# A change to a kernel

A Trainium2 kernel in Tile. Each change is traced through the code before it is run; then its result is given, and at the end why.

## The inputs

From the reference program:

~~~python
D_MODEL = 1024
BATCH = 1
SEQ = 1024
DEPTH = 2
N_MIXERS = 2
CONV_WIDTH = 3
HEAD_DIM = 64
N_Q_HEADS = D_MODEL // HEAD_DIM
N_KV_HEADS = 4
GROUP = N_Q_HEADS // N_KV_HEADS
WINDOW = 128
BLOCK = 128
D_FF = ((8 * D_MODEL // 3 + 255) // 256) * 256
QKV_WIDTH = (N_Q_HEADS + 2 * N_KV_HEADS) * HEAD_DIM
N_CONV_LAYERS = (DEPTH + 1) // 2
N_ATTN_LAYERS = DEPTH // 2
EPS = 1e-6
kernel_name = "hybrid_shortconv_swa_sink_alibi_swiglu"
_drawn_inputs = setup_inputs
def setup_inputs(seed: int = 0) -> dict:
    key = jax.random.key(seed)
    ks = jax.random.split(key, 14)
    f32 = jnp.float32
    d = D_MODEL
    def w(k, shape, fan_in):
        return jax.random.normal(k, shape, f32) * (fan_in ** -0.5)
    return {
        "x": jax.random.normal(ks[0], (BATCH, SEQ, d), f32),
        "conv_w_in": w(ks[1], (N_CONV_LAYERS, d, 3 * d), d),
        "conv_w": w(ks[2], (N_CONV_LAYERS, CONV_WIDTH, d), CONV_WIDTH),
        "conv_w_out": w(ks[3], (N_CONV_LAYERS, d, d), d),
        "attn_w_qkv": w(ks[4], (N_ATTN_LAYERS, d, QKV_WIDTH), d),
        "attn_q_gain": 1.0 + 0.05 * jax.random.normal(ks[5], (N_ATTN_LAYERS, HEAD_DIM), f32),
        "attn_k_gain": 1.0 + 0.05 * jax.random.normal(ks[6], (N_ATTN_LAYERS, HEAD_DIM), f32),
        "attn_sinks": 0.5 * jax.random.normal(ks[7], (N_ATTN_LAYERS, N_Q_HEADS), f32),
        "attn_w_o": w(ks[8], (N_ATTN_LAYERS, N_Q_HEADS * HEAD_DIM, d), N_Q_HEADS * HEAD_DIM),
        "norm_mixer": 1.0 + 0.05 * jax.random.normal(ks[9], (DEPTH, d), f32),
        "norm_ffn": 1.0 + 0.05 * jax.random.normal(ks[10], (DEPTH, d), f32),
        "ffn_w_gate_up": w(ks[11], (DEPTH, d, 2 * D_FF), d),
        "ffn_w_down": w(ks[12], (DEPTH, D_FF, d), D_FF),
    }
def setup_inputs(seed=0):
    import zlib
    import numpy as np
    out = dict(_drawn_inputs(seed))
    spreads = {}
    factors = {'attn_q_gain': 6.288, 'attn_k_gain': 6.275, 'attn_sinks': 200.0}
    for name, (base, spread) in spreads.items():
        noise = np.random.default_rng([zlib.crc32(name.encode()), seed]).standard_normal(out[name].shape)
        drawn = base * np.exp(spread * noise) if base else spread * noise
        out[name] = __import__('jax').numpy.asarray(drawn.astype(out[name].dtype))
    for name, factor in factors.items():
        out[name] = (out[name] * factor).astype(out[name].dtype)
    return out
~~~

## The kernel

This version passes the check below. Parts that the changes do not touch are left out, as marked.

~~~python
import heapq
from collections import deque
from contextlib import ExitStack
from types import SimpleNamespace
import concourse.bass as bass
import concourse.tile as tile
from concourse import mybir
from concourse._compat import with_exitstack
F32 = mybir.dt.float32
F32R = mybir.dt.float32r
AF = mybir.ActivationFunctionType
ALU = mybir.AluOpType
P = 128
D = 1024
T = 1024
NK = D // P
NB = T // P
HD = 64
NH = 16
DFF = 2816
NF = DFF // P
# ... lines 22 to 24 left out
NKV = 4
# ... lines 26 to 40 left out
GROUP = 4
# ... lines 42 to 48 left out
def trunk_kernel(ctx: ExitStack, tc: tile.TileContext, xT, small, table, w_in, w_out, w_kv, w_q, w_o, w_gu, w_dn, out):
    nc = tc.nc
    sb = ctx.enter_context(tc.tile_pool(name="sb", bufs=1))
    pm = ctx.enter_context(tc.tile_pool(name="pm", bufs=1, space=bass.MemoryType.PSUM))
# ... lines 53 to 55 left out
    def slot(tag, shape=(P, D), dtype=F32, bufs=1):
        uid[0] += 1
        return sb.tile(list(shape), dtype, tag=tag, name=f"{tag}_{uid[0]}", bufs=bufs)
# ... lines 59 to 61 left out
    def open_ends():
# ... lines 63 to 66 left out
        ends["pool"] = ends["stack"].enter_context(
            tc.tile_pool(name=f"pe{uid[0]}", bufs=1, space=bass.MemoryType.PSUM)
# ... lines 69 to 72 left out
    def bank(tag):
# ... lines 74 to 77 left out
        if tag in ("acc0", "acc1"):
            return ends["pool"].tile([P, 512], F32, tag=tag, name=f"{tag}_{uid[0]}", bufs=1)
        return pm.tile([P, 512], F32, tag=tag, name=f"{tag}_{uid[0]}", bufs=1)
    def plain(ap):
        return ap.bitcast(F32)
    class Weights:
        def __init__(self, tags=None):
            self.tags = tags
            self.raw = slot(tags[0]) if tags else slot("WR", bufs=2)
            self.hi = self.lo = None
        def alloc(self):
            if self.tags:
                self.hi, self.lo = (slot(t, dtype=F32R) for t in self.tags[1:])
                return
            self.hi = slot("WH", dtype=F32R, bufs=2)
            self.lo = slot("WL", dtype=F32R, bufs=2)
        def load(self, src, k0, n):
            c = slice(k0 * P, (k0 + n) * P)
            nc.sync.dma_start(self.raw[:, c].rearrange("p (k c) -> p k c", c=P), src)
        def load_pairs(self, src, k0, n):
            c = slice(k0 * P, (k0 + n) * P)
            p = slice(k0 // 2 * P, (k0 + n + 1) // 2 * P)
# ... lines 100 to 103 left out
        def split(self, k0, n, hi_eng, lo_eng):
            c = slice(k0 * P, (k0 + n) * P)
            if self.hi is None:
                self.alloc()
            if hi_eng is act:
                act.copy(self.hi[:, c], self.raw[:, c])
            else:
                hi_eng.tensor_copy(self.hi[:, c], self.raw[:, c])
            lo_eng.tensor_tensor(self.lo[:, c], self.raw[:, c], plain(self.hi)[:, c], ALU.subtract)
    def load_w(src, n, hi_eng=act, lo_eng=dve):
        w = Weights()
        w.load(src, 0, n)
        w.split(0, n, hi_eng, lo_eng)
        return w
    SPARE = ("P0", "P1")
    class Acc:
        def __init__(self, tags=("acc", "acc")):
            self.parts = [(bank(tags[h]), slice(h * 512, h * 512 + 512)) for h in range(len(tags))]
        def half(self, h):
            return self.parts[h][0]
    def product_step(ps, w, xs, k, first, last):
        wh = w.hi[:, k * P : (k + 1) * P]
        wl = w.lo[:, k * P : (k + 1) * P]
        for j in (0, 1):
            for h in (0, 1):
                c = slice(h * 512, h * 512 + 512)
                pe.matmul(ps.half(h), wh, xs[:, j, c], start=first and j == 0, stop=False)
            yield
        for h in (0, 1):
            c = slice(h * 512, h * 512 + 512)
# ... lines 134 to 139 left out
    def product_by_halves(ps, w, operands, n, chunk):
        i = 0
        for k0 in range(0, n, chunk):
            for h in (0, 1):
                c = slice(h * 512, h * 512 + 512)
                if k0 == 0:
                    ps.parts.append((bank("acc"), c))
                for k in range(k0, k0 + chunk):
                    kc = slice(k * P, (k + 1) * P)
                    for j, (wp, xp) in enumerate(((w.hi, 0), (w.hi, 1), (w.lo, 0))):
# ... lines 150 to 169 left out
    for tag in ("WR", "WH", "WL"):
        slot(tag, bufs=2)
# ... lines 172 to 181 left out
    def finish_x(stage, m, first, hi_eng=act, ss_eng=pool, parts=1):
# ... lines 183 to 187 left out
        cs = [slice(i * D // parts, (i + 1) * D // parts) for i in range(parts)]
        for c in cs:
            if hi_eng is act:
# ... lines 191 to 193 left out
        for c in cs:
            dve.scalar_tensor_tensor(xs[:, 1, c], X[m][:, c], g, plain(xs[:, 0, c]), ALU.mult, ALU.subtract)
# ... lines 196 to 198 left out
        else:
            sq = slot(("G2", "G11")[m % 2])
            act.activation(sq, X[m], AF.Square)
            ss_eng.tensor_tensor(state["ss"], state["ss"], sq, ALU.add)
    def rsqrt(y, m, shape):
        t = slot("rs_t", shape, bufs=2)
# ... lines 205 to 208 left out
        dve.tensor_scalar(t, t, -0.5, 1.5, ALU.mult, ALU.add)
        dve.tensor_tensor(y, y, t, ALU.mult)
    def token_r():
        r = slot("r", (P, NB))
        m = slot("rs_m", (P, NB))
        for h in range(2):
            c = slice(h * 4, h * 4 + 4)
# ... lines 216 to 219 left out
    def token_mean(h, m):
# ... lines 221 to 224 left out
        dve.tensor_scalar(m, ps[:, 0:4], 1.0 / D, EPS, ALU.mult, ALU.add)
    def token_r_rows():
        ss = state["ss"]
        one = slot("s0", (P, P), F32R)
        dve.memset(plain(one), 1.0)
        hi, lo = slot("G3", dtype=F32R), slot("G4", dtype=F32R)
        m, t, rb = slot("G2"), slot("G5"), slot("G0")
        for h in range(2):
            c = slice(h * 512, h * 512 + 512)
            act.copy(hi[:, c], ss[:, c])
            dve.tensor_tensor(lo[:, c], ss[:, c], plain(hi)[:, c], ALU.subtract)
            ps = bank(("P2", "P3")[h])
            pe.matmul(ps, one, hi[:, c], start=True, stop=False)
            pe.matmul(ps, one, lo[:, c], start=False, stop=True)
            dve.tensor_scalar(m[:, c], ps, 1.0 / D, EPS, ALU.mult, ALU.add)
# ... lines 240 to 243 left out
            dve.scalar_tensor_tensor(rb[:, c], t[:, c], 1.5, rb[:, c], ALU.add, ALU.mult)
        return rb
    def add_x(m, ps):
        for src, c in ps.parts:
            dve.tensor_tensor(X[m][:, c], src, X[m][:, c], ALU.add)
# ... lines 249 to 256 left out
    def conv_layer():
# ... lines 258 to 263 left out
        def load_parts(k, n):
            load_b(k, n)
            wx.load_pairs(w_in[2 * NK], k, n)
            wc.load_pairs(w_in[NK], k, n)
        def load_x(k, c=slice(0, D)):
# ... lines 269 to 271 left out
        dve.memset(plain(zero), 0.0)
# ... lines 273 to 275 left out
        load_x(0, slice(0, 512))
        load_b(0, 1)
        load_x(0, slice(512, D))
# ... lines 279 to 281 left out
        load_parts(1, 1)
        for k in range(NK):
            if 0 < k < NK - 1:
                load_x(k + 1)
                if k % 2:
                    load_parts(k + 1, 2)
            if k == 4:
                nc.sync.dma_start(cst[:, C_SINK:], small[:, C_SINK:])
            if k < 2 or k % 2 == 0:
                n = 1 if k < 2 else 2
                for w in (wb, wx, wc):
                    w.split(k, n, act, dve)
# ... lines 294 to 300 left out
        for k in range(0, NK, 2):
            wc1.split(k, 2, act, dve)
        line = Line()
        at = line.at
        line.end = -2 * 18 * MM
# ... lines 306 to 310 left out
        def mean():
# ... lines 312 to 316 left out
            dve.tensor_scalar(r["m"], ps[:, 0:NB], 1.0 / D, EPS, ALU.mult, ALU.add)
# ... lines 318 to 348 left out
        in_sums = [tc.dram_tile((4, P, 4 * P), F32, name=f"s0_{u}") for u in range(GROUP)]
        for u in range(GROUP):
            it = {}
            at(-30.0 + u, load_pair, it, f"A{2 + u}", *sources(u))
            at((-9.0, -5.5, 3.5, 6.0)[u], sums_in_place, it, 0, 4)
            at((-6.4, -2.9, 6.1, 8.6)[u], store_sums, it, in_sums[u])
        kept = {name: tc.dram_tile((P, T), F32, name=f"in_{name}") for name in ("b0", "x0", "c0", "c1")}
# ... lines 356 to 369 left out
        def t_sum(out_, a, b):
            dve.tensor_tensor(out_(), a(), b(), ALU.subtract)
        def part(p, odd, h):
            return lambda: X[2 * p + odd][:, halves[h]]
        def t2(p):
            def get():
                if p // 2 not in T2:
                    T2[p // 2] = slot("WL", (P, 2, HALF), bufs=2)
# ... lines 378 to 412 left out
        def taps(j, h, u_of, t):
# ... lines 414 to 419 left out
            def add(s):
                a = max(c.start, s)
                y = Y[j][:, a : c.stop]
                dve.scalar_tensor_tensor(y, u_of()[:, a - s : c.stop - s], w[2 - s], y, ALU.mult, ALU.add)
            at(t, first)
            at(t + 0.8, add, 1)
            at(t + 0.85, add, 2)
# ... lines 427 to 429 left out
        def unit_product(u, k, tag, direct):
# ... lines 431 to 450 left out
            def add(x):
                dve.tensor_tensor(x(), get(), x(), ALU.add)
            s3 = lambda: units[u, "s3"]
            flat = lambda: units[u, "sa"]
            def c22():
                dve.tensor_tensor(s3(), units[u, "b"], s3(), ALU.add)
            if k == 0:
                def f():
                    units[u, "sa"] = slot(sa_tags[u])
                    act.copy(sa(0), get())
                at(t + 0.05, f)
            if k == 1:
                at(t + 0.05, add, lambda: sa(0))
                if kind == "cc" and direct:
                    at(t + 0.8, gate, j, 0, lambda: sa(0))
            if k == 2:
                if direct:
                    at(t + 0.05, lambda: act.copy(sa(1), get()))
                else:
                    at(t + 0.05, add, lambda: sa(1))
            if k == 3 and direct:
                def f():
                    units[u, "s3"] = slot(f"s{u % 2}", (P, HALF))
                    act.copy(s3(), get())
# ... lines 475 to 478 left out
            if k == 3 and not direct:
                at(t + 0.05, add, s3)
                if kind == "bx":
                    at(t + 0.8, lambda: dve.tensor_tensor(sa(1), s3(), sa(1), ALU.mult))
            if k == 5 and not direct:
                def f():
                    if u in (2, 3):
                        units[u, "s3"] = X[2 * u - 2 - 2 * (u == 2)][:, lo_half]
                    else:
                        units[u, "s3"] = slot(f"s{u % 2}", (P, HALF))
                    act.copy(s3(), get())
                at(t + 0.05, f)
                at(t + 0.1, add, lambda: sa(1))
            if k == 6 and not direct:
                at(t + 0.05, lambda: act.copy(sa(1), get()))
            if k == 6 and direct:
                at(t + 0.05, add, lambda: sa(1))
# ... lines 496 to 518 left out
        def unit_weights(u, t):
            it = {}
            srcs = sources(u)
            def load1():
                units[u, "w1"] = slot("WR", (P, 2, 4 * P), bufs=2)
                nc.sync.dma_start(units[u, "w1"], srcs[0])
            def load2():
                units[u, "w2"] = slot("WH", (P, 2, 4 * P), bufs=2)
                nc.sync.dma_start(units[u, "w2"], srcs[1])
            def first():
                a, b = (slot("WL", (P, 2, 4 * P), bufs=2) for _ in range(2))
# ... lines 530 to 556 left out
        def back(name, tag, t):
            def load():
                R[name] = slot(tag)
                nc.sync.dma_start(R[name], kept[name])
            def mult(h):
                dve.tensor_tensor(R[name][:, halves[h]], R[name][:, halves[h]], rows[h], ALU.mult)
            at(t, load)
# ... lines 564 to 569 left out
        back("x0", "X0", t + 41.0)
# ... lines 571 to 578 left out
        def split_z(j, tag, h, t):
            it = {}
            def hi():
                if z[j] is None:
                    z[j] = pair_slot(tag)
                it["steps"] = split_steps(z[j][:, 0, halves[h]], z[j][:, 1, halves[h]], Y[j][:, halves[h]])
                it["steps"][0]()
            at(t, hi)
            at(t + 0.7, lambda: it["steps"][1]())
        def load_again(m, t):
            def load():
                X[m] = slot(f"X{m}")
                load_x(m)
            at(t, load)
# ... lines 593 to 616 left out
            raw_tags=("XS0", "XS1", "XS2", "XS3"),
            extra_tags=("XS6", "XS7"),
            line=line,
            lead_in=lead_in,
            slots=(
                ("XS0", "XS1"),
                ("XS2", "XS3"),
                ("XS4", "XS5"),
                ("A0", "A1"),
                ("XS6", "XS7"),
                ("A2", "A3"),
                ("A4", "A5"),
            ),
        )
        return line, mixer
    xres = [tc.dram_tile((P, T), F32, name=f"xres{m}") for m in range(NK)]
# ... lines 633 to 638 stand in the diff
        def __init__(self):
            self.end = 0.0
            self.parts = []
            self.heap = []
            self.n = 0
        def at(self, t, f, *args):
            self.n += 1
            heapq.heappush(self.heap, (t, self.n, f, args))
        def work(self, n, f, *args):
            self.parts.append((self.end, f, args))
            self.end += n * MM
        def until(self, t):
            while self.heap and self.heap[0][0] <= t + 1e-6:
                _, _, f, args = heapq.heappop(self.heap)
                f(*args)
# ... lines 654 to 657 left out
            self.until(1e9)
    def sums_of(a11, a12, a21, a22, s2, s3, s1, s4):
        return [
            lambda: dve.tensor_tensor(s3, a11, a21, ALU.subtract),
            lambda: dve.tensor_tensor(s2, a22, s3, ALU.subtract),
            lambda: dve.tensor_tensor(s4, a12, s2, ALU.subtract),
            lambda: dve.tensor_tensor(s1, a21, a22, ALU.add),
        ]
    def weight_sums(dst, w1, w2, j0, n, raw_tag, sum_tag, line=None, t=0.0):
        c = slice(j0 * P, (j0 + n) * P)
        it = {}
        def load():
            raw = slot(raw_tag, (P, 2, 2, 2 * P), bufs=2 if raw_tag == "WL" else 1)[:, :, :, 0 : n * P]
            nc.sync.dma_start(raw[:, 0], w1[:, :, c])
            nc.sync.dma_start(raw[:, 1], w2[:, :, c])
            it["raw"] = raw
        def add():
            raw = it["raw"]
            s = it["s"] = slot(sum_tag, (P, 4, 2 * P), bufs=2 if sum_tag == "WL" else 1)[:, :, 0 : n * P]
            for f in sums_of(raw[:, 0, 0], raw[:, 0, 1], raw[:, 1, 0], raw[:, 1, 1], s[:, 3], s[:, 0], s[:, 2], s[:, 1]):
                f()
        def store():
            nc.gpsimd.dma_start(dst[:, :, c].rearrange("s p c -> p s c"), it["s"])
        if line is None:
            load()
            add()
            store()
        else:
            line.at(t, load)
            line.at(t + 7.0, add)
            line.at(t + 9.5, store)
    def load_pair(it, tag, w1, w2):
        it["raw"] = slot(tag, (P, 2, 2, 4 * P))
        for i, w in enumerate((w1, w2)):
            nc.sync.dma_start(it["raw"][:, i], w)
    def sums_in_place(it, i=0, n=2):
        raw = it["raw"]
        a11, a12, a21, a22 = raw[:, 0, 0], raw[:, 0, 1], raw[:, 1, 0], raw[:, 1, 1]
        for o, a, b, op in (
            (a11, a11, a21, ALU.subtract),
            (a21, a21, a22, ALU.add),
            (a22, a22, a11, ALU.subtract),
            (a12, a12, a22, ALU.subtract),
        )[i : i + n]:
            dve.tensor_tensor(o, a, b, op)
    def store_sums(it, dst):
        nc.gpsimd.dma_start(dst.rearrange("s p c -> p s c"), it["raw"].rearrange("p w e c -> p (w e) c"))
    def split_steps(out_hi, out_lo, raw, lo_eng=dve):
        return (
            lambda: act.copy(out_hi, raw),
            lambda: lo_eng.tensor_tensor(out_lo, raw, plain(out_hi), ALU.subtract),
        )
    def scheme(line, ring_tags):
        at = line.at
        units = {}
        def rooms(tags):
            out_ = []
            for tag in tags:
                if tag in ("WH", "WL"):
                    out_.append(lambda tag=tag: (slot(tag, (P, 2, 4 * P), F32R, bufs=2), tag))
# ... lines 718 to 730 left out
        def load_raw(it, src, n):
            raw = slot(("WR", "WH")[raws["n"] % 2], (P, 4 * P), bufs=2)[:, 0 : n * P]
# ... lines 733 to 735 left out
        def split_granule(it, raw_of, n, room, t, lo_eng=dve):
            def hi():
                w, it["tag"] = room()
                it["w"] = w
                raw = raw_of()
                it["steps"] = split_steps(w[:, 0, 0 : n * P], w[:, 1, 0 : n * P], raw, lo_eng)
                it["steps"][0]()
            at(t, hi)
            at(t + 0.8, lambda: it["steps"][1]())
        def granule_work(it, n, ops_of, j, bank_of, start, stop, cut=1):
            for e in range(n):
                last = stop and e == n - 1
                def three(e=e, last=last):
# ... lines 749 to 751 left out
                    c = slice(e * P, (e + 1) * P)
                    parts = cut if last else 1
                    for i in range(parts):
                        q = slice(i * HALF // parts, (i + 1) * HALF // parts)
# ... lines 756 to 759 left out
        def ring_granule(n, ops_of, j, bank_of, start, stop, src=None, raw_of=None, room=None, split=True, lo_eng=dve, cut=1):
            it = {}
            t = line.end
            if src is not None:
                at(t - LEAD - 7.0, load_raw, it, src, n)
                raw_of = lambda: it["raw"]
            if split:
                split_granule(it, raw_of, n, room or ring_room, t - LEAD, lo_eng)
            granule_work(it, n, ops_of, j, bank_of, start, stop, cut)
            if split and room is None:
# ... lines 770 to 777 left out
        return SimpleNamespace(
# ... lines 779 to 788 left out
    def operands_of(line, slots):
        B = {k: [] for k in range(KINDS)}
        def put(k, p, src, t, lo_eng=dve):
            it = {}
            def hi():
                if not B[k]:
                    B[k] = [slot(tag, (P, 2, 2, HALF), F32R) for tag in slots[k]]
                o = B[k][p // 2][:, p % 2]
                it["steps"] = split_steps(o[:, 0, :], o[:, 1, :], src(), lo_eng)
                it["steps"][0]()
            line.at(t, hi)
            line.at(t + 0.9, lambda: it["steps"][1]())
        return B, put
    def channel_mixer(layer, next_stage, src_of, operands, raw_tags, extra_tags, slots, line, lead_in):
        at = line.at
        n_op = NK
        tail = n_op * 3 * MM
        unit = 12 * MM
        tools = scheme(line, [f"G{(3 + i) % RING}" for i in range(RING)])
        units, rooms, ring, ring_room = tools.units, tools.rooms, tools.ring, tools.ring_room
        load_raw, split_granule, granule_work = tools.load_raw, tools.split_granule, tools.granule_work
# ... lines 810 to 835 stand in the diff
            c = slice(h * HALF, h * HALF + HALF)
            if (h, m) not in tails:
                tag = ("P0", "P2", "P1")[m % 3] if layer and h == 0 else "acc"
                tails[h, m] = tail_weights(h, m, line.end), bank_at(("tail", h, m), "x", tag)
            w, get = tails[h, m]
            for k in ks:
                def three(k=k):
                    hi, lo = w()
                    xs = operands[k]
                    ps = get()
                    kc = slice(k * P, (k + 1) * P)
                    pe.matmul(ps, hi[:, kc], xs[:, 0, c], start=k == 0, stop=False, skip_group_check=True)
                    pe.matmul(ps, hi[:, kc], xs[:, 1, c], start=False, stop=False, skip_group_check=True)
                    pe.matmul(ps, lo[:, kc], xs[:, 0, c], start=False, stop=k == n_op - 1, skip_group_check=True)
                line.work(3, three)
        def tail_item(h, m, k0=0):
            c = slice(h * HALF, h * HALF + HALF)
            tail_part(h, m, range(k0, n_op))
            get = tails[h, m][1]
            t = line.end
            def square():
                if layer and h == 0 and m == 0:
                    units["sq"] = slot("A2", (P, 3, HALF))
                if m == 0:
                    state["ss", h] = units["sq"][:, 2] if layer and h == 0 else slot(f"s{h}", (P, HALF))
                    act.activation(state["ss", h], X[m][:, c], AF.Square)
                else:
                    if layer and h == 0:
# ... lines 864 to 867 left out
            at(t + 0.05, lambda: dve.tensor_tensor(X[m][:, c], get(), X[m][:, c], ALU.add))
            at(t + 0.8, square)
            at(t + 0.9, lambda: nc.gpsimd.dma_start(xres[m][:, c], X[m][:, c]))
            if m:
                at(t + 1.6, lambda: dve.tensor_tensor(state["ss", h], state["ss", h], units["sq", h, m], ALU.add))
        B, put = operands_of(line, slots)
        def half_chain(h, t):
# ... lines 875 to 880 left out
            def guess():
                v["m"] = slot("hr_m", (P, NB, 2), bufs=2)[:, 0:4, 0]
                v["r"] = slot("hr_t", (P, NB, 2), bufs=2)[:, 0:4, 0]
                dve.tensor_scalar(v["m"], v["ps"][:, 0:4], 1.0 / D, EPS, ALU.mult, ALU.add)
# ... lines 885 to 893 left out
        def scale(h, m):
            c = slice(h * HALF, h * HALF + HALF)
            g0 = C_GAIN + (1 if layer == 0 else 3) * NK
# ... lines 897 to 900 left out
        for m in range(NK):
            n = first_items.get((0, m), 0)
            begin1 += (n_op - n) * 3 * MM if n < n_op else 0.0
        origin = begin1 - 8 * tail
        begin2 = begin1 + 8 * tail
        for h in (0, 1):
            for m in range(NK):
                if first_items.get((h, m), 0) < n_op:
                    tail_item(h, m, first_items.get((h, m), 0))
        whole = len(raw_tags) == GROUP
        early = {(k, u): {} for k in range(3 if whole else 2) for u in range(GROUP)}
# ... lines 912 to 917 left out
        def load_first(u):
# ... lines 919 to 921 left out
            nc.sync.dma_start(pairs[u]["raw"][:, 0], w_gu[layer, u])
        for u in range(GROUP):
            if whole:
                t = (origin + 4.0, origin + 12.0, begin1 + 1.0, begin1 + 8.0)[u]
                at(t, load_pair, pairs[u], raw_tags[u], w_gu[layer, u], w_gu[layer, NF + u])
                ts = (t + 8.0, t + 10.0, t + 18.0)
                at(t + 12.0, sums_in_place, pairs[u], 0)
                at(t + (15.2 if u == 3 else 14.0), sums_in_place, pairs[u], 2)
                at(t + (16.7 if u == 3 else 15.5), store_sums, pairs[u], first_sums[layer][u])
# ... lines 931 to 933 left out
            for k in range(len(ts)):
                split_granule(early[k, u], lambda u=u, k=k: first_raw(u, k), 4, extra_rooms[u] if k == 2 else ring_room, ts[k])
# ... lines 936 to 950 left out
        def sum_t1(p):
            b11, b12, b21, b22 = t_lo(p)
            dve.tensor_tensor(b11, b12, b11, ALU.subtract)
        def sum_t2(p):
            if p % 2 == 0:
                T2[p // 2] = slot("WL", (P, 2, HALF), bufs=2)
            b11, b12, b21, b22 = t_lo(p)
            dve.tensor_tensor(T2[p // 2][:, p % 2], b22, b11, ALU.subtract)
        def sum_t3(p):
            b11, b12, b21, b22 = t_lo(p)
            dve.tensor_tensor(b12, b22, b12, ALU.subtract)
        def sum_t4(p):
            b11, b12, b21, b22 = t_lo(p)
            dve.tensor_tensor(b21, b21, T2[p // 2][:, p % 2], ALU.subtract)
# ... lines 965 to 989 left out
        def unit_product(u, k, tag, direct):
# ... lines 991 to 994 left out
            if u < GROUP:
                srcs = {0: w_gu[layer, u][:, 0], 1: w_gu[layer, u][:, 1], 4: w_gu[layer, NF + u][:, 1]}
                if (k, u) in early:
                    it = early[k, u]
# ... lines 999 to 1001 left out
                else:
                    src = srcs[k] if k in srcs else first_sums[layer][u][SUMS[k]]
# ... lines 1004 to 1016 left out
                def f():
                    units[u, "sa"] = slot(f"G{8 + u % 4}", (P, 2, HALF))
                    act.copy(sa(0), get())
                at(t + 0.05, f)
            if k == 1:
                at(t + 0.05, lambda: dve.tensor_tensor(sa(0), get(), sa(0), ALU.add))
# ... lines 1023 to 1025 left out
            def c22():
                dve.tensor_tensor(units[u, "s3"], units[u, "b"], units[u, "s3"], ALU.add)
            if k == 3:
                def f():
                    tag = f"s{u % 2}" if u not in (2, 3) else "X0" if u == 2 else "X2"
                    units[u, "s3"] = slot(tag, (P, HALF))
                    act.copy(units[u, "s3"], get())
# ... lines 1033 to 1037 left out
            if k == 4:
                def f():
                    H[u] = slot(("X4", "X6", "X1", "X3")[u % 4])
                    dve.tensor_tensor(H[u][:, lo_half], get(), sa(0), ALU.mult)
                def g():
                    nc.gpsimd.dma_start(hidden[layer][u // 4][u % 2, u // 2 % 2], H[u][:, lo_half])
                at(t + 0.05, f)
                at(t + 0.8, g)
            if k == 6:
                at(t + 0.05, lambda: dve.tensor_tensor(sa(1), get(), sa(1), ALU.add))
                at(t + 0.8, lambda: silu(sa(1)))
                at(t + 1.6, lambda: dve.tensor_tensor(H[u][:, hi_half], units[u, "s3"], sa(1), ALU.mult))
                if u % 2:
                    dst = hidden[layer][u // 4]
                    q = u // 2 % 2
                    tt = {}
                    def f():
                        tt["a"], tt["b"] = slot("X5", (P, 2, HALF)), slot("X7", (P, 2, HALF))
                        he = H[u - 1]
                        dve.tensor_tensor(tt["b"][:, 1], he[:, hi_half], he[:, lo_half], ALU.subtract)
                        dve.tensor_tensor(tt["a"][:, 0], H[u][:, hi_half], tt["b"][:, 1], ALU.subtract)
                    def g():
                        dve.tensor_tensor(tt["a"][:, 1], H[u][:, hi_half], H[u - 1][:, hi_half], ALU.subtract)
                        dve.tensor_tensor(tt["b"][:, 0], H[u][:, lo_half], tt["a"][:, 0], ALU.subtract)
# ... lines 1062 to 1075 left out
        def unit_weights(u, t):
            it = {}
            def load1():
                units[u, "w1"] = slot("WR", (P, 2, 4 * P), bufs=2)
                nc.sync.dma_start(units[u, "w1"], w_gu[layer, u])
            def load2():
                units[u, "w2"] = slot("WH", (P, 2, 4 * P), bufs=2)
                nc.sync.dma_start(units[u, "w2"], w_gu[layer, NF + u])
            def first():
                a, b = (slot("WL", (P, 2, 4 * P), bufs=2) for _ in range(2))
# ... lines 1086 to 1100 left out
        def next_operand(m, h, t):
            c = slice(h * HALF, h * HALF + HALF)
            def hi():
# ... lines 1104 to 1107 left out
            def lo():
                g = cst[:, C_GAIN + next_stage * NK + m : C_GAIN + next_stage * NK + m + 1]
                dve.scalar_tensor_tensor(xs[m][:, 1, c], X[m][:, c], g, plain(xs[m][:, 0, c]), ALU.mult, ALU.subtract)
            at(t, hi)
            at(t + 0.9, lo)
        def down_product(u, k, granules):
            m1, m2 = 2 * u, 2 * u + 1
            srcs = {0: w_dn[layer, m1][:, 0], 1: w_dn[layer, m1][:, 1], 4: w_dn[layer, m2][:, 1]}
            src = srcs[k] if k in srcs else down_sums[layer][u][SUMS[k]]
            name = {1: "d1", 5: "e", 6: "e"}.get(k, "d")
            get = bank_at(u, name, bank_tag(u, k))
            for g in granules:
                n = min(4, PAIRS - 4 * g)
                c = slice(4 * g * P, (4 * g + n) * P)
                last = 4 * g + n == PAIRS
                cut = 2 if next_stage is None and k == KINDS - 1 and u == GROUP - 1 else 1
# ... lines 1124 to 1128 left out
            c = slice(h * HALF, h * HALF + HALF)
            if cut > 1:
                for i, queue in enumerate((nc.sync, nc.scalar)):
                    q = slice(i * HALF // 2, (i + 1) * HALF // 2)
                    f = slice(c.start + q.start, c.start + q.stop)
                    at(t + 0.05, lambda q=q, f=f: dve.tensor_tensor(X[m][:, f], get()[:, q], X[m][:, f], ALU.add))
                    at(t + 0.05, lambda f=f, queue=queue: queue.dma_start(out[m * P : (m + 1) * P, f], X[m][:, f]))
                return
            at(t + 0.05, lambda: dve.tensor_tensor(X[m][:, c], get(), X[m][:, c], ALU.add))
            if k in (0, 2, 3):
                return
            if next_stage is not None:
                at(t + 0.9, lambda: nc.sync.dma_start(xmid[m][:, c], X[m][:, c]))
            if next_stage is None:
# ... lines 1143 to 1145 left out
            def square():
                sq = slot(f"s{h}", (P, HALF)) if first else slot("WL", (P, HALF), bufs=2)
# ... lines 1148 to 1153 left out
            if not first:
                at(t + 1.6, lambda: dve.tensor_tensor(state["ss", h], state["ss", h], units["sq", k, u], ALU.add))
# ... lines 1156 to 1158 left out
        steady_begins = line.end
        steady(GROUP, 0)
        steady(GROUP, 1)
        begin = line.end + 7 * (NF - GROUP) * unit - 2 * unit
        for u in range(GROUP, NF):
            more = u + 1 < NF
            unit_weights(u, line.end)
            for k in (2, 5, 3):
                steady(u, k)
            if more:
                steady(u + 1, 0)
            else:
                down_product(0, 0, [0])
            steady(u, 4)
            if more:
                steady(u, 6)
                steady(u + 1, 1)
            else:
                down_product(1, 0, [0])
                steady(u, 6)
        pieces = [(m, j, min(2, PAIRS - j)) for j in range(0, PAIRS, 2) for m in range(GROUP)]
        step = (begin - 14.0 - steady_begins - 12.0) / len(pieces)
        for i, (m, j, n) in enumerate(pieces):
            weight_sums(
                down_sums[layer][m], w_dn[layer, 2 * m], w_dn[layer, 2 * m + 1], j, n, "X0", "X2", line, steady_begins + 12.0 + step * i
            )
        order = ((0, 1, 2), (5, 3, 4), (6, 0, 1), (2, 4, 5), (3, 6, 0), (1, 2, 4), (5, 3, 6))
        slots2 = [[tag for k in ks for tag in slots[k]] for ks in order]
        down = 3 * PAIRS * MM
        staging = deque(["G10", "G11"])
        at(begin - 5 * unit, staging.append, "G8")
        at(begin + 8.5, staging.append, "G9")
        def load_hidden(k, i, t, t_split):
            n = min(2, PAIRS - 2 * i)
            it = {}
            def load():
                it["tag"] = staging.popleft()
                it["raw"] = slot(it["tag"], (P, 2, HALF))[:, 0:n]
                nc.sync.dma_start(it["raw"], hidden[layer][i][k, 0:n].rearrange("j p c -> p j c"))
            def hi():
                o = HB[k][i] = slot(slots2[k][i], (P, 2, 2, HALF), F32R)
                it["steps"] = split_steps(o[:, 0:n, 0, :], o[:, 0:n, 1, :], it["raw"])
                it["steps"][0]()
            def lo():
                it["steps"][1]()
                staging.append(it["tag"])
            at(t, load)
            at(t_split, hi)
            at(t_split + 1.2, lo)
        for i, d in enumerate((7.6, 7.0, 4.7, 4.2, 3.2, 1.6)):
            load_hidden(0, i, begin - d * unit, begin - (d - 2.2) * unit)
        for k in range(1, KINDS):
            s = begin + GROUP * down * k
            for i in range(SLOTS):
                load_hidden(k, i, s - 26.5 + 4.0 * i, s - 20.0 + 4.0 * i)
        def load_x(m):
            X[m] = slot(f"X{m}")
            nc.sync.dma_start(X[m], xres[m])
        for m, d in ((0, 1.0), (2, 1.5), (1, 2.0), (3, 2.5), (4, 17.0), (6, 20.0), (5, 22.0), (7, 22.5)):
            at(begin + d, load_x, m)
        for g in range(3):
            for u in range(0 if g else 2, GROUP):
                down_product(u, 0, [g])
        assert abs(line.end - begin - GROUP * down) < 1e-3
        for k in range(1, KINDS):
            if k == KINDS - 1 and next_stage is not None:
                t = line.end
                for i, (m, h) in enumerate([(m, 0) for m in range(NK)] + [(m, 1) for m in range(1, NK, 2)]):
# ... lines 1227 to 1233 stand in the diff
                    first_sums[1][u], w_gu[1, u], w_gu[1, NF + u], 2 * (i % 2), 2, "WL", "WL", line, begin + 20.0 + 12.0 * i
                )
        return SimpleNamespace(xs=xs, ring=ring, begin=begin)
    def attention_layer(line, mixer):
        at = line.at
        xs = mixer.xs
        end0 = line.end
        pt_tag, pv_tag = "acc2", "acc3"
        small_mm = 0.42
        small_turn = 0.42
        def prepare():
            act.preload_act_table_set("natural_log_exp_and_others")
            sinks = cst[:, C_SINK : C_SINK + NH]
            dve.tensor_scalar(sinks, sinks, -1.0, None, ALU.mult)
            state["qkg"] = slot("qkg", (P, 1))
# ... lines 1249 to 1253 left out
        def token_r(h):
            c = slice(h * 4, h * 4 + 4)
# ... lines 1256 to 1263 left out
        raw = {}
# ... lines 1265 to 1267 left out
        def split_kv(k):
            src = raw["kv", k // 2][:, k % 2]
            if k < 6:
                room = slot(("WR", "WH", "WL")[k // 2], (P, 2, 2 * NKV * HD), F32R, bufs=2)
            else:
                if k == 6:
                    raw["a2"] = slot("A2", (P, 2, 2, 2 * NKV * HD), F32R)
                room = raw["a2"][:, k - 6]
            WKV[k] = room
            return split_steps(room[:, 0], room[:, 1], src)
# ... lines 1278 to 1280 left out
        def split_q(k):
            if k < 4:
                room = slot(("A3", "A0", "A1", "A4")[k], (P, 2, D), F32R)
                WQ[k] = room[:, 0], room[:, 1]
            else:
                WQ[k] = tuple(slot(f"X{2 * (k - 4) + i}", dtype=F32R) for i in (0, 1))
            return split_steps(WQ[k][0], WQ[k][1], raw["q", k])
        def split_at(t, f, k, d):
            it = {}
            def hi():
                it["s"] = f(k)
                it["s"][0]()
            at(t, hi)
# ... lines 1294 to 1296 left out
        for k, t in enumerate((-13.6, -12.4, -11.2, -10.0, 1.3, 2.7, -4.0, -3.2)):
            split_at(end0 + t, split_kv, k, 0.8)
        for k, t in enumerate((-14.5, -14.4, -11.9, -9.2, -7.2, -4.5, -1.8, 0.2)):
            at(end0 + t, load_q, k)
        for k, t in enumerate((-2.0, -0.9, 0.2, 1.9, 3.9, 5.2, 6.6, 8.2)):
            split_at(end0 + t, split_q, k, 1.2)
        room = {}
        def load_table():
            room["T"] = slot("A5", (P, NH, P))
            nc.sync.dma_start(room["T"], table.rearrange("p (h c) -> p h c", c=P))
        at(end0 + 0.3, load_table)
        kv_ps, q_ps = {}, {}
        def piece(ps_of, b, k, w):
            def three():
                ps = ps_of()
                x = xs[k]
                t = slice(b * P, (b + 1) * P)
                hi, lo = w()
                pe.matmul(ps, x[:, 0, t], hi, start=k == 0, stop=False)
                pe.matmul(ps, x[:, 0, t], lo, start=False, stop=False)
                pe.matmul(ps, x[:, 1, t], hi, start=False, stop=k == NK - 1)
# ... lines 1318 to 1328 left out
        def q_piece(m, k):
            c = slice((m % 2) * HALF, (m % 2 + 1) * HALF)
            piece(get_bank(q_ps, m, q_tag(m)), m // 2, k, lambda: (WQ[k][0][:, c], WQ[k][1][:, c]))
        def mean_rows(d, b, n):
            d["m"] = slot("at_m", (P, 8), bufs=2)[:, 0:n]
            pool.tensor_scalar(d["m"], d["ss"], 1.0 / HD, tok["eps"][:, b : b + 1], ALU.mult, ALU.add)
        def guess_rows(d, b, n):
            d["y"] = slot("at_y", (P, 8), bufs=2)[:, 0:n]
            act.activation(d["y"], d["ss"], AF.Ln, scale=1.0 / HD, bias=tok["eps"][:, b : b + 1])
            act.activation(d["y"], d["y"], AF.Exp, scale=-0.5)
        def newton_rows(d, n):
            t = slot("at_t", (P, 8), bufs=2)[:, 0:n]
            pool.tensor_tensor(t, d["y"], d["y"], ALU.mult)
            pool.tensor_tensor(t, t, d["m"], ALU.mult)
            pool.tensor_scalar(t, t, -0.5, 1.5, ALU.mult, ALU.add)
            pool.tensor_tensor(d["y"], d["y"], t, ALU.mult)
        KV = {}
        def side_room(i):
            if "side" not in room:
                room["side"] = slot("G11", (P, 2, QUAD * P))
            return room["side"][:, i]
# ... lines 1350 to 1353 left out
        def dv_room(b):
            if ("dv", b % 2) not in room:
                room["dv", b % 2] = slot(("G10", "G3")[b % 2], (P, 2, NKV, 2, HD), F32R)
            return room["dv", b % 2]
        def v_room(b):
            if "v" not in room:
                room["v"] = [slot(f"G{8 + i}", (P, 2, NKV, 2, HD), F32R) for i in (0, 1)]
            return room["v"][b % 4 // 2][:, b % 2]
# ... lines 1362 to 1369 left out
        def kv_v_lo(b):
            v = v_room(b + 1)
            dve.scalar_tensor_tensor(
                v[:, :, 1, :], kv_heads(b, 1), tok["r"][:, b : b + 1], plain(v[:, :, 0, :]), ALU.mult, ALU.subtract
            )
        def kv_sum(b):
            KV[b]["ss"] = slot("at_s", (P, 8), bufs=2)[:, 0:NKV]
            dve.tensor_reduce(KV[b]["ss"], KV[b]["sq"], mybir.AxisListType.X, ALU.add)
# ... lines 1378 to 1386 left out
        def key_rooms(c):
            if "kz" not in room:
                room["kz"] = [slot(f"G{6 + i}", (P, 2, 2, 2, P), F32R) for i in (0, 1)]
            return room["kz"][c]
# ... lines 1391 to 1394 left out
        def key_hi(b, c, g):
            rows = slice(g * HD, (g + 1) * HD)
            act.activation(key_rooms(c)[rows, g, 0, b % 2, :], KT[b, c][rows, 0:P], AF.Copy, scale=state["qkg"][rows])
        def key_lo(b, c, g):
            rows = slice(g * HD, (g + 1) * HD)
            kz = key_rooms(c)
            dve.scalar_tensor_tensor(
# ... lines 1402 to 1404 left out
                plain(kz)[rows, g, 0, b % 2, :],
                ALU.mult,
                ALU.subtract,
            )
        def key_twice(b, c, g):
            rows, rest = slice(g * HD, (g + 1) * HD), slice((1 - g) * HD, (2 - g) * HD)
            kz = key_rooms(c)
            nc.sync.dma_start(plain(kz)[rest, g, :, b % 2, :], plain(kz)[rows, g, :, b % 2, :])
        def dv_sum(b, i):
            d, v, w = scratch(), plain(v_room(b + 1)), plain(v_room(b))
            if i == 0:
                pool.tensor_tensor(d, v[:, :, 0, :], w[:, :, 0, :], ALU.subtract)
            elif i == 1:
                pool.tensor_tensor(d, d, v[:, :, 1, :], ALU.add)
            else:
                pool.tensor_tensor(d, d, w[:, :, 1, :], ALU.subtract)
        def v_down(b, n=HD):
            nc.sync.dma_start(plain(v_room(b))[0:n], plain(v_room(b + 1))[0:n])
# ... lines 1423 to 1426 left out
        def dv_lo(b):
            d = dv_room(b)
            dve.scalar_tensor_tensor(
                d[0:HD, 0, :, 1, :], scratch()[0:HD], -1.0, plain(d)[0:HD, 0, :, 0, :], ALU.mult, ALU.subtract
            )
            pool.tensor_tensor(d[HD:P, 1, :, 1, :], scratch()[HD:P], plain(d)[HD:P, 1, :, 0, :], ALU.subtract)
        def dv_twice(b):
            d = plain(dv_room(b))
# ... lines 1435 to 1442 left out
        def q_sum(m):
            QC[m]["ss"] = slot("at_s", (P, 8), bufs=2)
            dve.tensor_reduce(QC[m]["ss"], QC[m]["x"], mybir.AxisListType.X, ALU.add)
# ... lines 1446 to 1459 left out
        def q_hi(m, e):
            if e == 0:
                Q[m] = slot(f"G{4 + m % 2}", (P, 2, QUAD * P), F32R)
            rows = slice(e * HD, (e + 1) * HD)
            act.copy(Q[m][rows, e], QC[m]["ps"][rows])
        def q_lo(m, e):
            rows, rest = slice(e * HD, (e + 1) * HD), slice((1 - e) * HD, (2 - e) * HD)
            dve.tensor_tensor(Q[m][rest, e], QC[m]["ps"][rows], plain(Q[m])[rows, e], ALU.subtract)
# ... lines 1468 to 1472 left out
        def e_room(u):
            if "E" not in room:
                room["E"] = slot("G2", (P, D + 16))[:, 0 : 2 * QUAD * (P + 1)].rearrange(
                    "p (i h c) -> p i h c", i=2, h=QUAD
                )
            return room["E"][:, u % 2]
        def scores(u):
# ... lines 1480 to 1483 left out
            twin = ends["pool"].tile([P, 2, 512], F32, tag="twin", name=f"twin_{u}", bufs=1)
# ... lines 1485 to 1501 left out
        def bias(u):
# ... lines 1503 to 1505 left out
            dve.tensor_tensor(e_room(u)[:, :, 0:P], o if b == 0 else p, room["T"][:, h : h + QUAD, :], ALU.add)
# ... lines 1507 to 1513 left out
        def least(u):
            S[u]["mx"] = slot("at_x", (P, QUAD), bufs=2)
            dve.tensor_reduce(S[u]["mx"], e_room(u), mybir.AxisListType.X, ALU.min)
        def exponents(u):
            den = S[u]["den"] = slot("at_d", (P, QUAD), bufs=2)
# ... lines 1519 to 1533 left out
        def turn_rooms():
            if "PT" not in room:
                room["PT"] = slot("G0", (P, 2, QUAD * P), F32R), slot("G1", (P, 2, 2, QUAD, HD), F32R)
            return room["PT"]
# ... lines 1538 to 1541 left out
        def turn_lo(u):
            t = turn_rooms()[0]
            dve.tensor_tensor(t[:, 1], S[u]["pt"], plain(t[:, 0]), ALU.subtract)
# ... lines 1545 to 1549 left out
        def under(u):
            o = plain(turn_rooms()[1])
# ... lines 1552 to 1571 left out
        def o_room(n):
            if n % 2 == 0:
                if "o" not in room:
                    room["o"] = slot("s1", (P, QUAD * P))
                return room["o"]
# ... lines 1577 to 1582 left out
        def o_add(u):
            o = o_rows(u)
            dve.tensor_tensor(o, S[u]["pv"][HD:P, :], o, ALU.add)
# ... lines 1586 to 1592 left out
        def o_lo(n, part=range(QUAD)):
            for i in part:
                pool.tensor_tensor(o_at(n, i, 1), o_room(n)[:, i * P : (i + 1) * P], plain(o_at(n, i, 0)), ALU.subtract)
        def lead_in(tail_part, tail_item):
# ... lines 1597 to 1625 left out
            def turn_keys(b, c, t_hi, t_lo):
                line.work(small_turn, key_turn, b, c)
                t_hi = line.end + 0.05 if t_hi is None else t_hi
                t_lo = line.end + 0.5 if t_lo is None else t_lo
# ... lines 1630 to 1780 left out
        channel_mixer(
            1,
            None,
            lambda m: w_o[m],
# ... lines 1785 to 1812 left out
def _small(inp):
# ... lines 1814 to 1819 left out
    for s, g in enumerate(gains):
# ... lines 1821 to 1827 left out
    c[:, C_ID : C_ID + P] = np.eye(P, dtype=f)
# ... lines 1829 to 1836 left out
def _layout(inp):
# ... lines 1838 to 1840 left out
    return {
# ... lines 1842 to 1848 left out
        "w_o": _tiles(inp["attn_w_o"][0][o_rows]),
        "w_gu": np.stack([_pair_tiles(w) for w in inp["ffn_w_gate_up"]]),
        "w_dn": np.stack([_pair_tiles(w) for w in inp["ffn_w_down"]]),
    }
_NAMES = ["xT", "small", "table", "w_in", "w_out", "w_kv", "w_q", "w_o", "w_gu", "w_dn"]
def kernel(**inputs):
# ... lines 1855 to 1859 left out
    args = [
        nc.dram_tensor(f"in_{n}", arrays[n].shape, mybir.dt.from_np(arrays[n].dtype), kind="ExternalInput").ap()
# ... lines 1862 to 1868 left out
~~~

## The check

Each version is built for the chip and then run in the instruction-level simulator with its race detector on. The run must end, and the outputs must be finite and agree with the reference within bounds. A version can fail by a data race, a semaphore race, a deadlock, NaN or inf, wrong values, a read of memory that it has not written, or a refusal by the build. The simulator fills memory that was never written with NaN and refuses most reads of bytes that still belong to an earlier tile. Tile gives a tile its slot at its first write; tiles of one tag take their slots in the order in which the code first writes them, while other ready work may be reordered; a deadlock over slots is found when the kernel is built.

## Change 1, to the kernel above

~~~diff
--- before.py
+++ after.py
@@ -633,6 +633,7 @@
     xmid = [tc.dram_tile((P, T), F32, name=f"xmid{m}") for m in range(NK)]
     first_sums = [[tc.dram_tile((4, P, 4 * P), F32, name=f"s1_{l}_{u}") for u in range(GROUP)] for l in range(2)]
     down_sums = [[tc.dram_tile((4, P, PAIRS * P), F32, name=f"s2_{l}_{u}") for u in range(GROUP)] for l in range(2)]
+    wo_parts = [tc.dram_tile((2, P, NK * P), F32, name=f"wo{m}") for m in range(NK)]
     hidden = [[tc.dram_tile((KINDS, 2, P, HALF), F32, name=f"h_{l}_{i}") for i in range(SLOTS)] for l in range(2)]
     lo_half, hi_half = slice(0, HALF), slice(HALF, T)
     class Line:
@@ -810,26 +811,25 @@
         ring_granule, bank_at = tools.ring_granule, tools.bank_at
         def tail_weights(h, m, t):
             it = {}
-            c = slice(0, n_op * P)
-            early = layer == 1 and h == 0 and 0 < m < 5
             def load():
                 it["w"] = Weights()
                 it["w"].load(src_of(m), 0, n_op)
             def hi():
+                c = slice(0, n_op * P)
                 it["w"].alloc()
                 it["steps"] = split_steps(it["w"].hi[:, c], it["w"].lo[:, c], it["w"].raw[:, c])
                 it["steps"][0]()
-            def lo(i):
-                h = slice(i * n_op * P // 4, (i + 1) * n_op * P // 4)
-                w = it["w"]
-                pool.tensor_tensor(w.lo[:, h], w.raw[:, h], plain(w.hi)[:, h], ALU.subtract)
-            at(t - (17.0 if early else 14.0), load)
-            at(t - (8.2 if early else 5.2), hi)
-            if early:
-                for i in range(4):
-                    at(t - (5.0 if m < 4 else 4.0) + 1.3 * i, lo, i)
+            def load_parts():
+                tag = ("WR", "WH", "WL")[(NK * h + m) % 3]
+                it["w"] = SimpleNamespace(hi=slot(tag, dtype=F32R, bufs=2), lo=slot(tag, dtype=F32R, bufs=2))
+                for e, room in enumerate((it["w"].hi, it["w"].lo)):
+                    nc.sync.dma_start(plain(room), wo_parts[m][e])
+            if layer == 1:
+                at(t - 13.0, load_parts)
             else:
-                at(t - (2.6 if layer == 1 and h == 0 and m == 5 else 4.2), lambda: it["steps"][1]())
+                at(t - 14.0, load)
+                at(t - 5.2, hi)
+                at(t - 4.2, lambda: it["steps"][1]())
             return lambda: (it["w"].hi, it["w"].lo)
         tails = {}
         def tail_part(h, m, ks):
@@ -1227,7 +1227,22 @@
                     next_operand(m, h, t + 0.5 + 2.0 * i)
             for u in range(GROUP):
                 down_product(u, k, [0, 1, 2])
+        def split_ahead(m, j, t):
+            c = slice(4 * j * P, 4 * (j + 1) * P)
+            it = {}
+            def load():
+                it["raw"] = slot("WL", (P, 4 * P), bufs=2)
+                nc.sync.dma_start(it["raw"].rearrange("p (k c) -> p k c", c=P), w_o[m][:, 4 * j : 4 * j + 4])
+            def split():
+                w = slot("WL", (P, 2, 4 * P), F32R, bufs=2)
+                for f in split_steps(w[:, 0], w[:, 1], it["raw"], pool):
+                    f()
+                nc.gpsimd.dma_start(wo_parts[m][:, :, c].rearrange("e p c -> p e c"), plain(w))
+            at(t, load)
+            at(t + 5.0, split)
         if layer == 0:
+            for i in range(2 * NK):
+                split_ahead(i // 2, i % 2, begin + 111.0 + 6.0 * i - (0.6 if i in (2, 7, 12) else 0.0))
             for i in range(2 * GROUP):
                 u = i // 2
                 weight_sums(
~~~

### Trace

1. Hunks in order.
   - Hunk 1 adds eight DRAM tiles `wo_parts[m]`, each (2, P, 1024) F32.
   - Hunk 2 rewrites `tail_weights`. Layer 1 now takes two F32R slots of one tag out of WR, WH, WL and fills them by DMA from `wo_parts` at t - 13.0. Layer 0 keeps the load, hi and lo steps at t - 14.0, t - 5.2 and t - 4.2.
   - Hunk 3 adds `split_ahead`, queued 16 times in layer 0 before the `weight_sums` loop. Each call takes two WL tiles, a raw one and a split one, and stores to `wo_parts`.

2. Hunk 1 and its indices. `split_ahead(i // 2, i % 2, ...)` gives (0,0), (0,1), (1,0) up to (7,1). The column slice is 0:512 for j = 0 and 512:1024 for j = 1, so all 8 tiles and both halves of both planes are written. `wo_parts[m][:, :, c].rearrange("e p c -> p e c")` is (128, 2, 512), and `plain(w)` is (128, 2, 512). The source `w_o[m][:, 4 * j : 4 * j + 4]` is (128, 4, 128), the block order that `Weights.load` already takes from `w_o[m]`, and the destination view of raw has the same shape. In `load_parts`, `wo_parts[m][e]` is (128, 1024), equal to the slot. Shapes and coverage agree.

3. Are the operands legal? `split_steps(w[:, 0], w[:, 1], it["raw"], pool)` emits an ACT copy into F32R and a Pool subtract, all in SBUF. The Trainium skill's PSUM page bars GpSimd from PSUM only, and nothing here is in PSUM. The stores and loads are F32 to F32, so no cast is asked of the HWDGE queue, and the rounded bit patterns travel unchanged. The matmul reads `hi[:, kc]` and `lo[:, kc]` as before.

4. Does the layer-1 read come after the write? Stores go out at begin + 116 up to about begin + 206 of layer 0, and `load_parts` runs for the layer-1 tail, after attention. DRAM tiles are tracked, so the load is ordered after the stores. Within layer 1 the tag index (8h + m) % 3 runs WR, WH, WL, WR, WH, WL, WR, WH for h = 0, and WL, WR, ... for h = 1. Consecutive pairs are in different tags, and each pair fills both slots of its tag. The other users of these tags near those times are partly in lines left out (the attention lead-in), so their full order cannot be laid out here.

5. WL order in layer 0, `split_ahead` alone. Load i is at begin + 111 + 6i, split i five later, load i+1 one after that. The first writes run raw0, w0, raw1, w1. With two slots, raw0 sits in one and w0 in the other; raw1 takes raw0's after the split, and w1 takes w0's after the store. For i = 2 the load moves to begin + 122.4, still after split 1 at begin + 122. For i = 7 it is 152.4 against split 6 at 152, and for i = 12 it is 182.4 against 182. The last load is at begin + 201, the last split at 206. No cycle arises inside this sequence.

6. WL order against the `weight_sums` loop. Those eight calls pass `"WL", "WL", line, begin + 20.0 + 12.0 * i`. Inside, `line.at(t, load)`, `line.at(t + 7.0, add)`, `line.at(t + 9.5, store)`. First trip: load at begin + 20, add at 27, store at 29.5. Middle trip i = 4: 68, 75, 77.5. Last trip i = 7: load at begin + 104, add at begin + 111, store at begin + 113.5. The first `split_ahead` load is at begin + 111.0 + 0 - 0.0, the same time as the last add. Which comes first?

7. The heap entry is `(t, self.n, f, args)`, so equal times are decided by n. Are the times equal in floating point? One is ((begin + 20) + 84) + 7 and the other begin + 111. Adding whole numbers rounds only where the sum enters a coarser binade, and the remaining whole-number shifts are multiples of that grid, so both forms land on the same value for a begin of hundreds. The `split_ahead` loop is written above the `weight_sums` loop under `if layer == 0:`, so its n is smaller. `until` pops in heap order, and the entries are queued before the parts are run. The split load is therefore issued before the add.

8. The first writes of WL then run: raw of sums 7 (its load at 104), raw of split 0 (111), sum tile of sums 7 (111), w of split 0 (116). Slots, with `bufs=2`:
   - raw of sums 7 takes the slot left by raw of sums 6, call it A.
   - raw of split 0 takes the slot left by the sum tile of sums 6 once its store (begin + 101.5) is done, call it B.
   - the sum tile of sums 7 must now get A or B at its first write, `dve.tensor_tensor(s3, a11, a21, ALU.subtract)`.

9. Can A be freed? Its readers are the four sums in `add`, all of which write the sum tile that is waiting for a slot, so A stays held. Can B be freed? Its readers are the ACT copy and the Pool subtract of split 0, both of which write `w = slot("WL", (P, 2, 4 * P), F32R, bufs=2)`. That tile also needs a WL slot, and in code order its first write comes after the sum tile's. So B waits on the sum tile, and the sum tile waits on A or B. Reordering of other ready work cannot help, since tiles of one tag keep their order.

10. Could another WL tile change this? A tile between 104 and 111 would be one of the squares, `slot("WL", (P, HALF), bufs=2)`. In `down_product` the return for k in (0, 2, 3) comes before them. A phase is 4 * 33 MM; if MM is near a fifth of a microsecond (its value is left out), k = 3 covers this time and no square is written. Even a square there would be released by its own reader and would leave the cycle standing, because no third slot appears. A square falling between a later raw and its w only delays the w, since its reader does not need w.

11. Weighing. Shapes, dtypes, coverage and the DRAM order hold. The tie at begin + 111 puts a WL raw tile between the last `weight_sums` raw tile and its sum tile, with two slots, and both holders depend on the tile that waits. This does not depend on run-time timing, and a cycle over slots is found when the kernel is built, ahead of any wrong value. The forecast is a deadlock at build time. The remaining doubt lies in unseen lines for MM and the run loop.

Verdict before the run: it deadlocks (chance of passing: 12 in 100).

### Result

The version deadlocked.

~~~text
DeadlockException: Deadlock detected!
Tile WL_1059_7097 (needed by I-7098, InstTensorTensor from kernel.py::662) is waiting for a slot of tag 'WL' of pool 'sb' (bufs=2); all of that tag's slots are held by WL_1048_7038, WL_1058_7095.
Tile WR_1065_7131 (needed by I-7132, InstDMACopy from kernel.py::735) is waiting for a slot of tag 'WR' of pool 'sb' (bufs=2); all of that tag's slots are held by WR_1050_7048, WR_1057_7086.
If the tiles on a line above must be live at the same time, raise bufs= for their tag or give some of them another tag.
  line 1880, in kernel: with tile.TileContext(nc) as tc:
~~~

## Trying a fix

Steps 6 to 9 found it. WL_1059_7097, needed at line 662, is the last weight_sums sum tile; its raw WL_1048_7038 and split 0's raw WL_1058_7095 hold both slots. WR_1065_7131 is likely a consequence. Only split 0's load ties, so only i = 0 must move later.

~~~diff
--- before.py
+++ after.py
@@ -1243,5 +1243,5 @@
         if layer == 0:
             for i in range(2 * NK):
-                split_ahead(i // 2, i % 2, begin + 111.0 + 6.0 * i - (0.6 if i in (2, 7, 12) else 0.0))
+                split_ahead(i // 2, i % 2, begin + (111.0 if i else 111.4) + 6.0 * i - (0.6 if i in (2, 7, 12) else 0.0))
             for i in range(2 * GROUP):
                 u = i // 2
~~~

The last sums now write their tile at begin + 111, before split 0 loads at 111.4. Their raw tile is then free for that load, and their stored sum tile for the split at 116.4, still ahead of load 1 at 117. No space is added. The remaining risk is a later fault that this one hid: the last split at 206 against the attention layer's WL rooms, or the layer-1 pairs against left-out users. Chance of passing: 72 in 100.

The patched version passed the check.

The run confirms that moving split 0's load behind the last sums removes both waits. The patched version was not run on a chip. It cures the fault for the check and keeps the whole change, giving up 0.4 of lead on one load and split. "only i = 0 must move later" is too strong: queueing the `split_ahead` loop below the `weight_sums` loop would also put the add first at an exact tie. That was not run.

## Why change 1 failed

The rule that decides the case is that first writes of one tag keep code order, here the order in which the heap is popped. A tile that is held until a later tile of its tag is written may not enter between another such pair when there are two slots. Before the change no `split_ahead` tile stood between them: the next `weight_sums` load came 5 after each add.

On a chip. The build stops while the instructions are being ordered, so no program exists and nothing reaches a chip.

The trace in hindsight. Steps 6 to 9 decided it, and they hold. Step 10 rests on a guess: MM and PAIRS are left out, and "k = 3 covers this time" holds to 111 only from MM of about 0.2102 (111 / 528); at exactly 0.2, phase k = 3 ends at 105.6. Its other argument, that a square leaves the cycle standing, does not need this.

Step 4's "after attention" is not shown by the printed lines: the attention layer's `lead_in` itself takes `tail_part` and `tail_item`, so parts of the tail may stand among the attention work. Step 4 left the layer 1 order of WR, WH and WL open. The patched version passed with those lines unchanged, so that order builds and runs in the check, though the pass does not lay it out.

To carry over. When a new user of a two-slot tag is scheduled beside an old one that holds one tile while it needs a second, list all first writes of the tag in heap order, ties included, and check that no tile falls between such a pair while needing a later tile of the same tag to be released.
